# A change to a kernel

A Trainium2 kernel in raw Bass. Each change is traced through the code before it is run; then its result is given, and at the end why.

## The inputs

From the reference program:

~~~python
D_MODEL = 1024
BATCH = 1
SEQ = 1024
DEPTH = 1
CTX_LEN = 256
GRID_W = 64
D_MIX = D_MODEL
D_LRU = D_MIX // 2
LRU_BLOCKS = 8
LRU_BLOCK_W = D_LRU // LRU_BLOCKS
CONV_W = 4
LRU_C = 8.0
GLA_HEADS = 4
D_GLA_V = D_MIX - D_LRU
D_GLA_K = D_GLA_V // 2
GLA_DK = D_GLA_K // GLA_HEADS
GLA_DV = D_GLA_V // GLA_HEADS
GATE_RANK = 16
GATE_TAU = 16.0
GLA_CHUNK = 64
N_EXPERTS = 32
TOP_K = 4
D_EXPERT = D_MODEL
SWIGLU_LIMIT = 7.0
SWIGLU_ALPHA = 1.702
MOE_BLOCK = 128
N_MOD = 6
DEEPNORM_ALPHA = (2.0 * DEPTH) ** 0.25
DEEPNORM_BETA = (8.0 * DEPTH) ** -0.25
LN_EPS = 1e-5
RMS_EPS = 1e-6
SPLIT_SIZES = (D_LRU, D_LRU, D_GLA_K, D_GLA_K, D_GLA_V, D_GLA_V, GATE_RANK)
D_IN = sum(SPLIT_SIZES)
SPLIT_POINTS = tuple(sum(SPLIT_SIZES[:i + 1]) for i in range(len(SPLIT_SIZES) - 1))
kernel_name = "hymba_rglru_gla_moe_dit_layer"
f32 = jnp.float32
~~~

The reference program's inputs, by name, type and shape:

~~~text
x: float32 [1, 1024, 1024]
c: float32 [1, 1024]
ctx: float32 [1, 256, 1024]
c_ctx: float32 [1024]
w_ada: float32 [1, 1024, 6144]
b_ada: float32 [1, 6144]
w_in: float32 [1, 1024, 2576]
conv_w: float32 [1, 4, 512]
conv_b: float32 [1, 512]
lru_wa: float32 [1, 2, 8, 64, 64]
lru_ba: float32 [1, 2, 512]
lru_wx: float32 [1, 2, 8, 64, 64]
lru_bx: float32 [1, 2, 512]
lru_lam: float32 [1, 2, 512]
gla_wa: float32 [1, 2, 16, 256]
gla_ba: float32 [1, 2, 256]
gla_norm_g: float32 [1, 512]
w_out: float32 [1, 1024, 1024]
ln1_g: float32 [1, 1024]
ln1_b: float32 [1, 1024]
w_router: float32 [1, 1024, 32]
b_router: float32 [1, 32]
w_gate: float32 [1, 32, 1024, 1024]
b_gate: float32 [1, 32, 1024]
w_up: float32 [1, 32, 1024, 1024]
b_up: float32 [1, 32, 1024]
w_down: float32 [1, 32, 1024, 1024]
b_down: float32 [1, 32, 1024]
ln2_g: float32 [1, 1024]
ln2_b: float32 [1, 1024]
~~~

## The kernel

This version passes the check below. Parts that the changes do not touch are left out, as marked.

~~~python
import math
from contextlib import ExitStack
import concourse.bass as bass
from concourse import mybir
ALU = mybir.AluOpType
ACT = mybir.ActivationFunctionType
AX_X = mybir.AxisListType.X
F32 = mybir.dt.float32
I32 = mybir.dt.int32
U32 = mybir.dt.uint32
P = 128
BANK = 512
# ... lines 13 to 15 left out
        self.eng, self.sem, self.n = eng, sem, 0
    def link(self, ins):
        self.n += 1
        ins.then_inc(self.sem, 1)
        self.eng.wait_ge(self.sem, self.n)
def layer(nc, x, c, ctx, c_ctx, w_ada, b_ada, w_in, conv_w, conv_b, lru_wa, lru_ba, lru_wx, lru_bx,
          lru_lam, gla_wa, gla_ba, gla_norm_g, w_out, ln1_g, ln1_b, w_router, b_router, w_gate,
          b_gate, w_up, b_up, w_down, b_down, ln2_g, ln2_b, out):
    SEQ, D = x.shape[1], x.shape[2]
    CTX = ctx.shape[1]
    L = SEQ + CTX
    GRID_W = 64
    ROWS = SEQ // GRID_W
    KD = D // P
    NT, NTC = SEQ // P, CTX // P
    D_LRU = conv_w.shape[2]
    JL = D_LRU // P
    DK, DV = 64, 128
    HEADS = (D - D_LRU) // DV
    PAIRS = HEADS // 2
    RANK = gla_wa.shape[2]
    CH = 64
    NCH, NCHC = SEQ // CH, CTX // CH
# ... lines 39 to 44 left out
    MAXJ = NE - 1 + SEQ * TOPK // P
# ... lines 46 to 56 left out
    h2_dram = nc.dram_tensor("h2_rows", [SEQ, D], F32).ap()
    acc_dram = nc.dram_tensor("stream_rows", [SEQ, D], F32).ap()
    tab_dram = nc.dram_tensor("job_table", [P, NC], I32).ap()
    ctxs = ExitStack()
    with ctxs:
        def sb(name, shape, dt=F32):
            return ctxs.enter_context(nc.sbuf_tensor(name, shape, dt))
        def sem(name):
            return ctxs.enter_context(nc.semaphore(name))
        ident = sb("ident", [P, P])
        ones = sb("ones", [P, P])
        tri = sb("tri", [P, P])
        masks = sb("masks", [P, 2, P], I32)
# ... lines 70 to 80 left out
        arena = sb("arena", [P, AW])
        def reg(off, *shape):
            n = 1
            for s in shape:
                n *= s
            assert off + n <= AW
            v = arena[:, off:off + n]
            if len(shape) == 2:
                v = v.rearrange("p (a b) -> p a b", a=shape[0])
            if len(shape) == 3:
                v = v.rearrange("p (a b c) -> p a b c", a=shape[0], b=shape[1])
            if len(shape) == 4:
                v = v.rearrange("p (a b c d) -> p a b c d", a=shape[0], b=shape[1], c=shape[2])
            return v
        O_YT, O_XL, O_QT, O_KT, O_V, O_AL, O_U, O_L, O_W, O_Z = (
            0, 8192, 13312, 15360, 17920, 23040, 24320, 34560, 39680, 42752)
        YT = reg(O_YT, KD, SEQ)
        XL = reg(O_XL, JL, L)
        QT = reg(O_QT, PAIRS, SEQ)
        KT = reg(O_KT, PAIRS, L)
        V = reg(O_V, NT + NTC, HEADS * DV)
        AL = reg(O_AL, L)
        wada1 = [reg(off, 2, 4 * BANK) for off in (0, 4096, O_U, O_U + 4096)]
# ... lines 104 to 106 left out
        arow1 = ada_flat[:, 2048:2048 + BANK]
        prow = reg(O_L, P)
        xin = reg(O_QT, NT + NTC, D)
        uT = reg(O_U, KD, L)
        wv = reg(4096, KD, BANK)
        WRING = 3
        wring = [reg(O_W + 1024 * s, KD, P) for s in range(WRING)]
        lA, lB, lC, lT = (reg(O_L + L * i, L) for i in range(4))
        lH = YT[:, 0:JL]
        gelu_ = reg(O_L + 4096, 2, BANK)
        gLA = reg(O_XL, 2, L)
        gMask = reg(O_XL + 3 * L, L)
        gZ = [[gLA[:, 0], gLA[:, 1]], [lruw[:, :, :].rearrange("p a b -> p (a b)")[:, 0:L]] * 2]
        gBC = [reg(O_XL + 2 * L, L), reg(AW - L, L)]
        gQ = [reg(off, 2, SEQ) for off in (O_L, O_W)]
        gK = [reg(off + 2048, 2, SEQ) for off in (O_L, O_W)]
# ... lines 123 to 129 stand in the diff
        X1 = reg(O_X1, NT, D)
        o = O_X1 + 8192
        xres = reg(o, 2, D); o += 2048
        ybuf = reg(o, 2, D); o += 2048
        h2b = reg(o, 2, D); o += 2048
        h2T = reg(o, KD, P); o += 1024
        ln1r = reg(o, 2, D); o += 2048
        wrt = reg(o, KD, NE); o += 256
        o += 2048
        O_RT = o
        o = O_X1 + 18432
# ... lines 141 to 187 left out
        slots = masks[:, 0, :].bitcast(F32)
        jobcol = masks[:, 1, 0:JOBS].bitcast(F32)
# ... lines 190 to 219 left out
        psall = ctxs.enter_context(nc.psum_tensor("psall", [P, 8 * BANK], F32))
        ps = [psall[:, i * BANK:(i + 1) * BANK] for i in range(8)]
        psG, psU = psall[:, 0:2 * BANK], psall[:, 2 * BANK:4 * BANK]
        psT, psY = psall[:, 4 * BANK:6 * BANK], psall[:, 6 * BANK:8 * BANK]
        FULL = [(0, P, 0, 0, D)]
        HALF = [(HT * j, HT * j + HT, 0, BANK * j, BANK) for j in range(2)]
        QUARTER = [(QR * j, QR * j + QR, BANK, QW * j, QW) for j in range(4)]
        JOB_KINDS = {4: (FULL, 0, D), 3: (HALF + QUARTER, 0, BANK + QW), 2: (HALF, 0, BANK), 1: (QUARTER, BANK, BANK + QW)}
# ... lines 228 to 235 left out
            sem("d_adaw"), sem("ada2_mm"), sem("arow1_out"), sem("arow1_ready"), sem("ada_summed"))
        d_x = [sem(f"d_x{i}") for i in range(3)]
        d_win = [sem(f"d_win{i}") for i in range(WRING)]
        par_turned, par_ready, cs_ready = sem("par_turned"), sem("par_ready"), sem("cs_ready")
        ada_used, ada1_ready, adarow_done = sem("ada_used"), sem("ada1_ready"), sem("adarow_done")
        x_turned, uT_act, uT_dve = sem("x_turned"), sem("uT_act"), sem("uT_dve")
        proj_done, proj_act, proj_dve, conv_started = sem("proj_done"), sem("proj_act"), sem("proj_dve"), sem("conv_started")
        lru_mm, lru_sig, lru_exp, lru_b2, lru_sqrt, lru_ix, lru_done, cl_ready = (
            sem("lru_mm"), sem("lru_sig"), sem("lru_exp"), sem("lru_b2"), sem("lru_sqrt"), sem("lru_ix"),
            sem("lru_done"), sem("cl_ready"))
# ... lines 246 to 252 stand in the diff
            sem("sc_mm"), sem("sc_ready"), sem("o_mm"), sem("ssq_ready"), sem("rms_root"), sem("rr_ready"),
            sem("on_act"), sem("on_dve"), sem("on_turned"), sem("gla_done"))
        d_wout, d_ln1 = sem("d_wout"), sem("d_ln1")
        d_xres = [sem("d_xres0"), sem("d_xres1")]
        out_mm, y_gated, x1_ready, h2_ready, h2_stored, h2_turned, h2T_ready, logit_mm = (
            sem("out_mm"), sem("y_gated"), sem("x1_ready"), sem("h2_ready"), [sem("h2_stored0"), sem("h2_stored1")],
            sem("h2_turned"), sem("h2T_ready"), sem("logit_mm"))
        d_rt, sel_ready, rank_mm = sem("d_rt"), sem("sel_ready"), sem("rank_mm")
        list_in, list_mm, list_ready = sem("list_in"), sem("list_mm"), sem("list_ready")
        x_scaled, x_stored = sem("x_scaled"), [sem("x_stored0"), sem("x_stored1")]
# ... lines 263 to 283 left out
        CG = CV + HEADS * DV
        CA = CG + HEADS * DV
# ... lines 286 to 318 left out
        prep = [[("ada", NADA)], [("z", 0)], [("z", 1), ("zln", 0)], [("zln", 1), ("cum", 0)], [("cum", 1), ("eqk", 0)],
                [("gqk", 0), ("eqk", 1)], [("z", 2), ("gqk", 1)], [("zln", 2)], [("cum", 2)], [("z", 3)], [("zln", 3)],
                [("cum", 3)]]
# ... lines 322 to 332 left out
        def uT_out(n):
            if n >= 16:
                return uT[:, n % 8, SEQ:L]
            return uT[:, n % 8, BANK * (n // 8):BANK * (n // 8 + 1)].rearrange("p (w i r) -> p w i r", i=4, r=4)
# ... lines 337 to 361 left out
        def o_at(T, h):
            return ps[4 + 2 * h + T // 4][:, (T % 4) * P:(T % 4 + 1) * P]
        block = ctxs.enter_context(nc.Block())
        @block.sync
        def _(sp):
            wada_v = w_ada[0].rearrange("(k p) n -> p k n", p=P)
            for j in range(4):
                sp.dma_start(wada1[j], wada_v[:, 2 * j:2 * j + 2, 0:4 * BANK]).then_inc(d_wada[j], 16)
# ... lines 370 to 399 left out
            sp.dma_start(ada_flat, b_ada[0:1, 2 * D:6 * D].partition_broadcast(P).rearrange("p a n -> p (a n)")).then_inc(d_bada, 16)
            for j in range(4):
                sp.dma_start(wa_sb[32 * j:32 * j + RANK, :, :], gla_wa[0].rearrange("d r n -> r d n")).then_inc(d_lruw, 16)
            sp.wait_ge(ada_used, 1)
            sp.dma_start(wv, win_v[:, :, CV:CV + BANK]).then_inc(d_wv, 16)
            at_tile = WRING
            for what, i in plan:
                if what == "ada" and i + 1 < NADA:
                    ada_piece(i + 1)
                if what == "job" and at_tile < len(tiles) and i == last_tile[at_tile - WRING]:
                    proj_tile(at_tile)
# ... lines 411 to 416 stand in the diff
            sp.dma_start(xres[:, 0], x[0, 0:P, :]).then_inc(d_xres[0], 16)
            for i, v in enumerate((ln1_g, ln1_b)):
                sp.dma_start(ln1r[:, i], v.partition_broadcast(P).rearrange("p a n -> p (a n)")).then_inc(d_ln1, 16)
            sp.dma_start(wrt, w_router[0].rearrange("(k p) e -> p k e", p=P)).then_inc(d_rt, 16)
            sp.dma_start(brt, b_router.partition_broadcast(P).rearrange("p a n -> p (a n)")).then_inc(d_rt, 16)
            def gu_pieces(e, u):
                for q in range(GUP):
                    if u is not None:
                        sp.wait_ge(gu_used, GUP * u + (q + 1))
                    w_v = (w_gate, w_up)[q % 2][0].rearrange("e (q c p) n -> e q p c n", c=2, p=P)[:, q // 2]
                    sp.dma_start(ring[q], w_v[ds(e, 1)].rearrange("a p c n -> p (a c) n")).then_inc(d_gu[q], 16)
# ... lines 428 to 445 left out
            sp.dma_start(tab[0:1, :], tab_dram[0:TROWS].rearrange("a b -> (a b)").unsqueeze(0)).then_inc(tab_ready, 16)
# ... lines 447 to 490 left out
        def gate_up(pe, kind, u, order_, k0, k1, first=False):
# ... lines 492 to 494 left out
            for sweep in sweeps:
                for q in range(k0, k1):
# ... lines 497 to 506 left out
                    for k in (2 * (q // 2), 2 * (q // 2) + 1):
                        w = ring[q][:, k % 2]
                        if sweep == "full":
                            for s in range(2):
                                mm = pe.matmul(ps[2 * g + s], xT[:, k, :], w[:, s * BANK:(s + 1) * BANK],
                                               start=(k == 0), stop=(k == KD - 1))
                        if sweep == "half":
                            for j in range(2):
                                mm = pe.matmul(ps[2 * g][HT * j:HT * j + HT, :], xT[:, k, 0:HT], w[:, j * BANK:(j + 1) * BANK],
                                               start=(k == 0), stop=(k == KD - 1), skip_group_check=True)
                        if sweep == "quarter":
                            r = slice(QUARTER_AT[kind], QUARTER_AT[kind] + QR)
                            for j in range(4):
                                mm = pe.matmul(ps[2 * g + 1][QR * j:QR * j + QR, 0:QW], xT[:, k, r], w[:, j * QW:(j + 1) * QW],
                                               start=(k == 0), stop=(k == KD - 1), skip_group_check=True)
                    if sweep == sweeps[-1]:
                        mm.then_inc(gu_used, 1)
        def down(pe, kind, u, order_):
# ... lines 525 to 528 left out
            for sweep in sweeps:
                for k in range(KD):
# ... lines 531 to 535 left out
                    if sweep == "full":
                        for s in range(2):
                            mm = pe.matmul(ps[6 + s], aT[:, k, :], w[:, s * BANK:(s + 1) * BANK],
                                           start=(k == 0), stop=(k == KD - 1))
                    if sweep == "half":
                        for j in range(2):
                            mm = pe.matmul(ps[6][HT * j:HT * j + HT, :], aT[:, k % 4, HT * (k // 4):HT * (k // 4) + HT],
                                           w[:, j * BANK:(j + 1) * BANK],
                                           start=(k == 0), stop=(k == KD - 1), skip_group_check=True)
                    if sweep == "quarter":
                        for j in range(4):
                            mm = pe.matmul(ps[7][QR * j:QR * j + QR, 0:QW], aT[:, 4 + k % 2, QR * (k // 2):QR * (k // 2) + QR],
                                           w[:, j * QW:(j + 1) * QW],
                                           start=(k == 0), stop=(k == KD - 1), skip_group_check=True)
                    if k % 2 and sweep == sweeps[-1]:
                        mm.then_inc(dn_used, 1)
        def by_kind(eng, t, what):
            with eng.If(t > 2):
                with eng.If(t > 3):
                    what(4)
                with eng.Else():
                    what(3)
                eng.nop()
            with eng.Else():
                with eng.If(t == 2):
                    what(2)
                with eng.If(t == 1):
                    what(1)
# ... lines 564 to 571 left out
        def turn(pe, src, n, first=0):
            for k in range(first, n):
                mm = pe.transpose(psT[:, k * P:(k + 1) * P], src[:, k * P:(k + 1) * P], ident[:, :])
            return mm
        @block.tensor
        def _(pe):
            pe.wait_ge(const_ready, 1)
            pe.wait_ge(d_par, 16 * 10)
            pe.transpose(ps[0][:, 0:NPAR], prow[0:NPAR, :], ident[0:NPAR, 0:NPAR]).then_inc(par_turned, 1)
            pe.wait_ge(cs_ready, 1)
            for k in range(KD):
                if k % 2 == 0:
                    pe.wait_ge(d_wada[k // 2], 16)
                for j in range(4):
                    mm = pe.matmul(ps[1][32 * j:32 * j + 2, :], csil[:, k, :], wada1[k // 2][:, k % 2, j * BANK:(j + 1) * BANK],
                                   start=(k == 0), stop=(k == KD - 1), skip_group_check=True)
            mm.then_inc(ada_used, 1)
            def turn_ada():
                pe.wait_ge(arow1_ready, 4)
                for q in range(2 * KD):
                    j, m = q // 4, q % 4
                    r = slice(32 * j, 32 * j + 2)
                    mm = pe.transpose(ps[j][:, 2 * m:2 * m + 2], arow1[r, m * P:(m + 1) * P], ident[r, r])
# ... lines 595 to 607 left out
            for grp, (t0, t1) in enumerate(((0, 4), (4, 8), (8, 10))):
                pe.wait_ge(d_x[grp], 16 * (4 if grp < 2 else 1))
                for k in range(KD):
# ... lines 611 to 613 left out
                    for i, t in enumerate(range(t0, t1)):
                        mm = pe.transpose(ps[4 + n % 4][:, i * P:(i + 1) * P], xin[:, t, k * P:(k + 1) * P], ident[:, :])
# ... lines 616 to 635 left out
            for what, i in plan:
                if what in ("gate_r", "gate_i"):
                    g, (j, d) = what == "gate_i", (i // 2, i % 2)
# ... lines 639 to 649 left out
                if what == "ada":
# ... lines 651 to 657 left out
                if what == "z":
                    decay_logits(i // 2, i % 2)
                if what != "job" or i < 3:
# ... lines 661 to 669 left out
                else:
                    w = tiles[n][3]
                    if i == 0 or jobs[i - 1][3] != n:
                        pe.wait_ge(d_win[n % WRING], 16 * (n // WRING + 1))
                    if kind == "alow":
                        for kk in range(2):
                            for q in range(4):
                                k = 2 * q + kk
                                mm = pe.matmul(ps[i % JB][32 * q:32 * q + w, 0:seg[1] - seg[0]], wring[n % WRING][:, k, 0:w],
                                               uT[:, k, seg[0]:seg[1]], start=(kk == 0), stop=(kk == 1), skip_group_check=True)
                    for k in range(KD if kind != "alow" else 0):
                        mm = pe.matmul(ps[i % JB][0:w, 0:seg[1] - seg[0]], wring[n % WRING][:, k, 0:w],
                                       uT[:, k, seg[0]:seg[1]], start=(k == 0), stop=(k == KD - 1))
                mm.then_inc(proj_done, 1)
# ... lines 684 to 693 stand in the diff
                        mm = pe.transpose(ps[bank][:, c * P:(c + 1) * P], gLA[:, d, t * P:(t + 1) * P], ident[:, :])
                    mm.then_inc(ke_turned, 1)
            def chunk_states(pr, g, d):
                if g == 0:
                    pe.wait_ge(ke_ready, 5 * pr + 5)
                if g:
                    pe.wait_ge(s_ready, state_at(pr, g - 1, d, STATE_GROUPS[g - 1][-1]))
                for n in STATE_GROUPS[g]:
                    T, c = order[d][n] // 2, order[d][n] % 2
                    for h in range(2):
                        mm = pe.matmul(ps[2 * d + c][64 * h:64 * h + 64, (n // 2 % 4) * DV:(n // 2 % 4 + 1) * DV],
                                       gKT[64 * c:64 * c + 64, d, T, 64 * h:64 * h + 64],
                                       V[64 * c:64 * c + 64, T, (2 * pr + h) * DV:(2 * pr + h + 1) * DV],
                                       start=True, stop=True, skip_group_check=True)
                mm.then_inc(kv_mm, 1)
            def scores(pr, T):
                if T >= 2:
                    pe.wait_ge(sc_ready, 2 * (NT * pr + T - 1))
                for d in range(2):
                    for h in range(2):
                        mm = pe.matmul(ps[2 * (T % 2) + h][:, d * P:(d + 1) * P],
                                       gK[pr][64 * h:64 * h + 64, d, T * P:(T + 1) * P],
                                       gQ[pr][64 * h:64 * h + 64, d, T * P:(T + 1) * P], start=True, stop=True)
                mm.then_inc(sc_mm, 1)
            def outputs(pr, T):
                pe.wait_ge(sc_ready, 2 * (NT * pr + T + 1))
# ... lines 720 to 729 stand in the diff
                        mm = pe.matmul(o_at(T, h)[64 * c:64 * c + 64], gQ[pr][64 * h:64 * h + 64, d, ch * CH:(ch + 1) * CH],
                                       gS[64 * h:64 * h + 64, d, slot(order[d].index(ch)), :], start=False,
                                       stop=(d == 1), skip_group_check=True)
# ... lines 733 to 738 stand in the diff
                        scores(pr, T + 1)
                    outputs(pr, T)
            def turn_outputs(pr):
                for T in range(NT):
                    pe.wait_ge(on_act, NT * pr + 4 * (T // 4) + 4)
                    if pr:
                        pe.wait_ge(on_dve, 4 * (T // 4) + 4)
                    for h in range(2):
# ... lines 747 to 753 stand in the diff
            mix(0)
            turn_keys(1)
            for g in range(3):
                for d in range(2):
                    chunk_states(1, g, d)
            turn_outputs(0)
            mix(1)
            def ranks(T):
                pe.wait_ge(sel_ready, T + 1)
                if T:
                    pe.matmul(ps[7][:, T * NE:(T + 1) * NE], ones[:, :], Mc[:, T - 1, :], start=True, stop=False,
                              skip_group_check=True)
                pe.matmul(ps[7][:, T * NE:(T + 1) * NE], tri[:, :], Mx[:, T, :], start=(T == 0), stop=True,
                          skip_group_check=True).then_inc(rank_mm, 1)
            def out_lru(t):
                if t >= 2:
                    pe.wait_ge(y_gated, 2 * (t - 1))
                for s in range(2):
                    for k in range(JL):
                        pe.matmul(ps[2 * (t % 2) + s][:, :], YT[:, k, t * P:(t + 1) * P],
                                  wout[:, k, s * BANK:(s + 1) * BANK], start=(k == 0), stop=False)
            def out_gla(t):
                for s in range(2):
                    for k in range(JL, KD):
                        mm = pe.matmul(ps[2 * (t % 2) + s][:, :], YT[:, k, t * P:(t + 1) * P],
                                       wout[:, k, s * BANK:(s + 1) * BANK], start=False, stop=(k == KD - 1))
                    mm.then_inc(out_mm, 1)
            def turn_rows(T):
# ... lines 782 to 784 left out
                for k in range(KD):
                    mm = pe.transpose(ps[4 + k // 4][:, (k % 4) * P:(k % 4 + 1) * P],
                                      X1[:, T, k * P:(k + 1) * P], ident[:, :])
                    if k % 4 == 3:
                        mm.then_inc(h2_turned, 1)
            def first_rows(T):
                pe.wait_ge(list_in, T + 1)
                pe.matmul(ps[0][:, 0:TOPK], first_is[:, T, :], id1[:, T, :], start=(T == 0), stop=(T == NT - 1),
                          skip_group_check=True).then_inc(list_mm, 1)
# ... lines 794 to 805 left out
            pe.wait_ge(sc_ready, 4 * NT)
# ... lines 807 to 814 left out
            for q in range(2 * KD):
                mm = pe.transpose(ps[6][:, 2 * NE + 2 * q:2 * NE + 2 * q + 2],
                                  adarow[0:2, 1 + q // KD, (q % KD) * P:(q % KD + 1) * P], ident[0:2, 0:2])
# ... lines 818 to 831 left out
            pe.matmul(ps[7][:, NT * NE:(NT + 1) * NE], ones[:, :], Mc[:, NT - 1, :], start=True, stop=True,
                      skip_group_check=True).then_inc(rank_mm, 1)
# ... lines 834 to 836 left out
            pe.matmul(ps[0][:, TOPK:2 * TOPK], spread4, first4, start=True, stop=True,
                      skip_group_check=True).then_inc(list_mm, 1)
            def job_lists():
# ... lines 840 to 847 left out
                for t in range(4):
                    for p0, p1, _, _, _ in QUARTER:
                        mm = pe.matmul(ps[5][p0:p1, 2 * JOBS * t:2 * JOBS * (t + 1)], ident[:, QR * t:QR * (t + 1)],
                                       rows2[:, 0, :, :].rearrange("p j a -> p (j a)"), start=True, stop=True,
                                       skip_group_check=True)
                mm.then_inc(list_mm, 1)
                for p0, p1, _, _, _ in HALF:
                    mm = pe.matmul(ps[6][p0:p1, 0:2 * JOBS], ident[:, 0:HT],
                                   rows2[:, 0, :, :].rearrange("p j a -> p (j a)"), start=True, stop=True,
                                   skip_group_check=True)
# ... lines 858 to 888 left out
        def _(act):
# ... lines 890 to 917 left out
            def logit_size(pr, d):
                n = 3 * (2 * pr + d)
                if pr:
                    act.wait_ge(eq_act, 2 * d + 2)
                    act.wait_ge(ends_in, 2 * d + 2)
                    act.wait_ge(ends_exp, 2 * d + 2)
# ... lines 924 to 933 left out
            def decays(pr, d):
                n = 2 * pr + d
                act.wait_ge(cum_step, 2 * n + 2)
                act.activation(gQ[pr][:, d], gBC[d][:, 0:SEQ], ACT.Exp, scale=1.0 / 16).then_inc(eq_act, 1)
                act.activation(gK[pr][:, d], gBC[d][:, 0:SEQ], ACT.Exp, scale=-1.0 / 16).then_inc(eq_act, 1)
            def end_decays(pr, d):
                n = 2 * pr + d
                act.wait_ge(ends_in, 2 * n + 2)
                act.activation(gLA[:, d], gLA[:, d], ACT.Exp, scale=1.0 / 16).then_inc(ends_exp, 1)
                act.activation(decay[:, pr, d], decay[:, pr, d], ACT.Exp, scale=1.0 / 16).then_inc(ends_exp, 1)
            act.wait_ge(cl_ready, 2)
            for what, i in plan:
                if what == "z":
# ... lines 947 to 950 left out
                if what == "zln":
                    log_term(i // 2, i % 2)
                    continue
                if what == "eqk":
# ... lines 955 to 957 left out
                if what in ("ada", "cum", "gqk"):
                    continue
                if what in ("gate_r", "gate_i"):
                    g, (j, d) = what == "gate_i", (i // 2, i % 2)
# ... lines 962 to 971 left out
                elif what == "decay":
# ... lines 973 to 977 left out
                elif what == "scan":
                    act.wait_ge(lru_b2, i + 1)
                    act.activation(lB, lB, ACT.Sqrt).then_inc(lru_sqrt, 1)
                else:
                    kind, j, seg, n = jobs[i]
                    src = ps[i % JB]
                    if kind == "conv":
                        act.wait_ge(proj_done, i + 1)
                        to, of = XL[:, j, seg[0]:seg[1]], src[:, 0:seg[1] - seg[0]]
                        if seg[0] < SEQ:
                            to, of = grid_cols(XL[:, j, 0:SEQ], seg[0] // ROWS, seg[1] // ROWS), half(src)
# ... lines 989 to 991 left out
                    elif by_act[i]:
                        act.wait_ge(proj_done, i + 1)
                        if kind == "v":
                            act.copy(V[:, j, :], src[:, :]).then_inc(proj_act, 1)
                        elif kind == "gate":
                            ng = 2 * j + seg[0] // BANK
# ... lines 998 to 1014 left out
            def squares(pr, T):
# ... lines 1016 to 1019 left out
                for h in range(2):
                    mm = act.activation(gN[:, T, h, :], o_at(T, h),
                                        ACT.Square, accum_out=ssq[:, 2 * T + h:2 * T + h + 1])
                mm.then_inc(ssq_ready, 1)
            def root(pr):
# ... lines 1025 to 1027 left out
                act.activation(ssq[:, :], ssq[:, :], ACT.Sqrt, scale=1.0 / DV, bias=eps_rms[:, :]).then_inc(rms_root, 1)
            def scaled(pr, T, h):
                return act.activation(gN[:, T, h, :], o_at(T, h),
# ... lines 1031 to 1157 left out
        def _(dve):
# ... lines 1159 to 1185 left out
            pada = psall[:, 0:4 * BANK].rearrange("p (j n) -> p j n", j=4)[:, :, 0:KD].rearrange("p j (k a) -> p j k a", a=2)
# ... lines 1187 to 1206 left out
            def cumulate(pr, d):
                n = 2 * pr + d
                dve.wait_ge(z_min, 3 * n + 3)
                dve.wait_ge(z_log, 2 * n + 2)
                dve.tensor_tensor(gZ[pr][d], gZ[pr][d], gBC[d], ALU.subtract).then_inc(cum_step, 1)
                dve.wait_ge(cum_step, 2 * n + 1)
                dve.wait_ge(gla_const, 1)
                if d == 0:
                    dve.tensor_tensor_scan(gBC[0], gMask, gZ[pr][0], 0.0, ALU.mult, ALU.add).then_inc(cum_step, 1)
                else:
                    dve.tensor_tensor_scan(arena_rev(gBC[1], L), gMask, arena_rev(gZ[pr][1], L), 0.0, ALU.mult,
                                           ALU.add).then_inc(cum_step, 1)
            def chunk_ends(pr, d):
# ... lines 1220 to 1226 left out
                dve.tensor_copy(decay[:, pr, d].unsqueeze(2), btot).then_inc(ends_in, 1)
                dve.tensor_tensor(ke3, btot.to_broadcast([P, NS, CH]), bc3, ALU.subtract).then_inc(ends_in, 1)
            def decayed_rows(pr, d):
                n = 2 * pr + d
                dve.wait_ge(eq_act, 2 * n + 1)
                dve.tensor_tensor(gQ[pr][:, d], gQ[pr][:, d], QT[:, pr], ALU.mult)
                dve.wait_ge(eq_act, 2 * n + 2)
                dve.tensor_tensor(gK[pr][:, d], gK[pr][:, d], KT[:, pr, 0:SEQ], ALU.mult).then_inc(qk_decayed, 1)
            def decayed_keys(pr, d):
                n = 2 * pr + d
                dve.wait_ge(ends_exp, 2 * n + 1)
                dve.tensor_tensor(gLA[:, d], gLA[:, d], KT[:, pr], ALU.mult).then_inc(qk_decayed, 1)
            nconv = 0
            for what, i in plan:
                if what == "ada":
# ... lines 1242 to 1251 left out
                            mm = dve.scalar_tensor_tensor(out=ada_sum, in0=wada2[:, k], scalar=csil[:, k, 0:1], in1=ada_sum,
                                                          op0=ALU.mult, op1=ALU.add)
                            if k < KD - 1:
                                link(mm)
                        mm.then_inc(ada_summed, 1)
                    else:
                        dve.wait_ge(adarow_done, NADA)
                        dve.tensor_scalar(adarow[:, 2], adarow[:, 2], 1.0, None, ALU.add).then_inc(adarow_done, 1)
                if what == "z":
                    if i == 0:
                        dve.wait_ge(lru_done, 2 * JL)
# ... lines 1263 to 1269 stand in the diff
                if what == "gqk":
                    decayed_rows(0, i)
                    decayed_keys(0, i)
                if what == "decay":
                    dve.wait_ge(lru_exp, 2 * i + 1)
                    link(dve.tensor_tensor(lT, lA, lA, ALU.mult))
                    dve.wait_ge(lru_exp, 2 * i + 2)
                    dve.scalar_tensor_tensor(out=lB, in0=lT, scalar=1.0, in1=lB, op0=ALU.add,
                                             op1=ALU.mult).then_inc(lru_b2, 1)
                elif what == "scan":
                    j, d = i // 2, i % 2
# ... lines 1281 to 1284 left out
                    cs = slice(SEQ, L) if d == 0 else slice(L - 1, SEQ - 1, -1)
                    hc = lT[:, SEQ:L] if d == 0 else lT[:, L - 1:SEQ - 1:-1]
                    link(dve.tensor_tensor_scan(hc, lA[:, cs], lC[:, cs], 0.0, ALU.mult, ALU.add))
                    last = lT[:, L - 1:L] if d == 0 else lT[:, SEQ:SEQ + 1]
                    if d == 0:
                        dve.tensor_tensor_scan(lH[:, j], lA[:, 0:SEQ], lC[:, 0:SEQ], last, ALU.mult,
                                               ALU.add).then_inc(lru_done, 1)
                        dve.wait_ge(lru_done, i + 1)
                    else:
                        link(dve.tensor_tensor_scan(arena_rev(lT, SEQ), arena_rev(lA, SEQ), arena_rev(lC, SEQ), last,
                                                    ALU.mult, ALU.add))
                        dve.tensor_tensor(lH[:, j], lH[:, j], lT[:, 0:SEQ], ALU.add).then_inc(lru_done, 1)
                        dve.wait_ge(lru_done, i + 1)
                if what != "job":
# ... lines 1299 to 1301 left out
                if kind == "gate":
                    dve.wait_ge(proj_act, freed[i][1])
                    yh = grid_half(YT[:, j], seg)
                    dve.tensor_tensor(yh, yh, half(gelu_[:, (2 * j + seg[0] // BANK) % 2]), ALU.mult).then_inc(gated, 1)
                if by_act[i]:
                    continue
                if kind == "conv":
# ... lines 1309 to 1312 left out
                    blocks = [(ps[(i - 1) % JB], 0), (src, 1)] if seg[0] < SEQ else [(src, None)]
                    for bank, hf in blocks:
                        for tap, sh in ((0, -2), (1, -1), (3, 1)):
                            if hf is None:
                                a, b = max(0, -sh), CTX - max(0, sh)
                                to, of = XL[:, j, SEQ + a:SEQ + b], bank[:, a + sh:b + sh]
                            else:
                                nw = GRID_W // 2
                                a, b = max(0, nw * hf - sh), min(GRID_W, nw * hf + nw - sh)
                                to = grid_cols(XL[:, j, 0:SEQ], a, b)
# ... lines 1323 to 1327 left out
                    continue
                dve.wait_ge(proj_done, i + 1)
                if kind == "v":
                    dve.tensor_copy(V[:, j, :], src[:, :]).then_inc(proj_dve, 1)
                elif kind == "alow":
                    s0, s1 = seg
                    dve.tensor_copy(AL[:, s0:s1], src[:, 0:s1 - s0]).then_inc(proj_dve, 1)
                else:
                    s0, s1 = seg
                    dst, scale = (QT, DK ** -0.5) if kind == "q" else (KT, 1.0)
                    dve.tensor_scalar(dst[:, j, s0:s1], src[:, 0:s1 - s0], scale, None, ALU.mult).then_inc(proj_dve, 1)
# ... lines 1339 to 1345 stand in the diff
                    chn = order[d][n]
                    pk = ps[2 * d + chn % 2][:, (n // 2 % 4) * DV:(n // 2 % 4 + 1) * DV]
                    if n == 0:
                        if pr and d == 0:
                            dve.wait_ge(o_mm, NT * pr)
                        dve.tensor_copy(gS[:, d, slot(1), :], pk).then_inc(s_ready, 1)
                        dve.wait_ge(ends_exp, 4 * pr + 2 * d + 2)
                    else:
                        dve.wait_ge(s_ready, state_at(pr, g - (n == STATE_GROUPS[g][0]), d, n - 1))
                        dve.scalar_tensor_tensor(out=gS[:, d, slot(n + 1), :], in0=gS[:, d, slot(n), :],
                                                 scalar=decay[:, pr, d, chn:chn + 1], in1=pk, op0=ALU.mult,
                                                 op1=ALU.add).then_inc(s_ready, 1)
            def causal(pr, T):
# ... lines 1359 to 1369 stand in the diff
                    dve.wait_ge(on_act, NT)
                dve.reciprocal(rr[:, :], ssq[:, :]).then_inc(rr_ready, 1)
            def gate_outputs(pr, tiles_):
                for T in tiles_:
                    dve.wait_ge(on_turned, NT * pr + 4 * (T // 4) + 4)
                    for h in range(2):
                        H = 2 * pr + h
                        yv = YT[:, JL + H].rearrange("p (r w) -> p w r", w=GRID_W)[:, 8 * T:8 * T + 8, :]
                        ov = o_at(T, h).rearrange("p (w r) -> p w r", r=ROWS)
                        dve.scalar_tensor_tensor(out=yv, in0=ov, scalar=par[:, C_GN + H:C_GN + H + 1], in1=yv, op0=ALU.mult,
                                                 op1=ALU.mult).then_inc(gla_done, 1)
            for g in range(3):
                for d in range(2):
# ... lines 1383 to 1394 stand in the diff
                if g == 0:
                    invert(0)
            gate_outputs(0, range(NT // 2))
            for T in range(2):
                causal(1, T)
            gate_outputs(0, range(NT // 2, NT))
            for T in range(2, NT):
                causal(1, T)
            invert(1)
            dve.wait_ge(rr_ready, 2)
            for T in range(NT):
                dve.tensor_scalar(gN[:, T, 1, :], o_at(T, 1),
# ... lines 1407 to 1411 left out
            def stats(v):
                for s in range(2):
                    link(dve.bn_stats(st[:, 6 * s:6 * s + 6], v[:, s * BANK:(s + 1) * BANK]))
# ... lines 1415 to 1419 left out
            def select(T):
# ... lines 1421 to 1425 left out
                link(dve.tensor_tensor(OH[:, T], iot.unsqueeze(1).to_broadcast([P, TOPK, NE]),
                                       ixf[:, T, 0:TOPK].unsqueeze(2).to_broadcast([P, TOPK, NE]), ALU.is_equal))
# ... lines 1428 to 1443 left out
            for t in range(NT):
                yv = ybuf[:, t % 2]
                if t == 1:
# ... lines 1447 to 1452 left out
                    link(dve.tensor_reduce(spread4[:, 0:QR], ident[:, :].rearrange("p (t i) -> p i t", t=4), AX_X, ALU.add))
                    link(dve.tensor_copy(spread4[:, QR:P].rearrange("p (a i) -> p a i", a=3),
                                         spread4[:, 0:QR].unsqueeze(1).to_broadcast([P, 3, QR])))
                    link(dve.tensor_reduce(quarter_of, ident[:, :].rearrange("p (t i) -> p t i", t=4), AX_X, ALU.add))
# ... lines 1457 to 1462 left out
                for s in range(2):
                    q = slice(s * BANK, (s + 1) * BANK)
# ... lines 1465 to 1470 left out
                link(dve.tensor_scalar(yv, yv, mv[:, 0:1], small[:, 49:50], ALU.subtract, ALU.mult))
# ... lines 1472 to 1483 left out
            dve.tensor_tensor(ev, mx8[:, :, 0:TOPK], mx8[:, :, 0:1].to_broadcast([P, NT, TOPK]), ALU.subtract).then_inc(top_exp_in, 1)
# ... lines 1485 to 1575 left out
            link(dve.scalar_tensor_tensor(out=r(PAD), in0=r(NJ), scalar=4.0, in1=r(NQ), op0=ALU.mult, op1=ALU.subtract))
            link(dve.tensor_tensor(r(JS), r(IJ), r(NJ), ALU.subtract))
# ... lines 1578 to 1590 left out
            link(dve.tensor_tensor(U[:, 12:13], uf, U[:, 3:4], ALU.subtract))
# ... lines 1592 to 1597 left out
            link(dve.tensor_scalar(U[:, 13:14], r(IJ)[:, NE - 1:NE], uf, 1.0, ALU.subtract, ALU.is_equal))
# ... lines 1599 to 1616 left out
            pad_of = r(PAD).unsqueeze(1).to_broadcast([P, NT, NE])
# ... lines 1618 to 1621 left out
            link(dve.scalar_tensor_tensor(out=over, in0=r(JS).unsqueeze(1).to_broadcast([P, NT, NE]), scalar=float(P), in1=over,
                                          op0=ALU.mult, op1=ALU.add))
            link(dve.tensor_tensor(Gx, ranks_, over, ALU.add))
            link(dve.tensor_tensor(tmpO, OH, Gx.unsqueeze(2).to_broadcast([P, NT, TOPK, NE]), ALU.mult))
# ... lines 1626 to 1635 left out
            link(dve.tensor_tensor(topw, ev, rc.unsqueeze(2).to_broadcast([P, NT, TOPK]), ALU.mult))
            dve.wait_ge(x_scaled, NT)
            dve.wait_ge(h2_ready, NT)
            for T in range(0, NT, 2):
                Ts = slice(T, T + 2)
                dve.tensor_tensor(slot_is[:, Ts], slots.unsqueeze(1).unsqueeze(1).to_broadcast([P, 2, TOPK, P]),
                                  slotf[:, Ts].unsqueeze(3).to_broadcast([P, 2, TOPK, P]), ALU.is_equal)
                link(dve.tensor_tensor(job_is[:, Ts, :, :, 1], jobcol.unsqueeze(1).unsqueeze(1).to_broadcast([P, 2, TOPK, JOBS]),
                                       jobf[:, Ts].unsqueeze(3).to_broadcast([P, 2, TOPK, JOBS]), ALU.is_equal))
                link(dve.tensor_tensor(job_is[:, Ts, :, :, 0], job_is[:, Ts, :, :, 1],
                                       id1[:, Ts].unsqueeze(3).to_broadcast([P, 2, TOPK, JOBS]), ALU.mult))
                link(dve.tensor_tensor(job_is[:, Ts, :, :, 1], job_is[:, Ts, :, :, 1],
                                       topw[:, Ts].unsqueeze(3).to_broadcast([P, 2, TOPK, JOBS]), ALU.mult))
# ... lines 1649 to 1685 left out
            with dve.Fori(0, OUTER) as o4:
                with dve.If(typ_of(dve, typ_p) + typ_of(dve, typ_c) > 0):
                    with dve.Fori(0, INNER) as i4:
                        u = o4 * INNER + i4
                        with dve.If(typ_of(dve, typ_p) + typ_of(dve, typ_c) > 0):
# ... lines 1691 to 1693 left out
                            with dve.If(tp > 0):
# ... lines 1695 to 1702 left out
                                with dve.Else():
# ... lines 1704 to 1713 left out
                                    for q in range(2):
                                        link(dve.bn_stats(st[:, 6 * q:6 * q + 6], late[:, 2, q * BANK:(q + 1) * BANK]))
                                    link(dve.bn_aggr(mv, st))
                                    dve.nop().then_inc(var_ready, 1)
                                    finish(2, mv[:, 0:1], ALU.subtract)
# ... lines 1719 to 1749 left out
        def _(pool):
            ch = Chain(pool, pch)
            link = ch.link
            link(pool.memset(ident[:, :], 0.0))
            pool.affine_select(out=ident[:, :], in_=ident[:, :], compare_op=ALU.not_equal, fill=1.0, base=0,
# ... lines 1755 to 1757 left out
            link(pool.memset(ones[:, :], 1.0))
            link(pool.memset(eps_ln[:, :], LN_EPS))
            link(pool.memset(eps_rms[:, :], RMS_EPS))
            link(pool.affine_select(out=tri[:, :], in_=ones[:, :], compare_op=ALU.is_gt, fill=0.0, base=0,
                                    pattern=[[1, P]], channel_multiplier=-1))
            mf = fmask
            for d in range(2):
                sgn = 1 - 2 * d
                link(pool.affine_select(out=mf, in_=ones[:, :], compare_op=ALU.is_ge, fill=0.0, base=0,
                                        pattern=[[sgn, P]], channel_multiplier=-sgn))
                if d == 0:
# ... lines 1769 to 1779 stand in the diff
                if t == 0:
                    pool.iota(tokid, pattern=[[P, NT], [0, TOPK]], base=0, channel_multiplier=1).then_inc(iota_ready, 1)
                    pool.iota(ioti2, pattern=[[1, NE]], base=0, channel_multiplier=0).then_inc(iota_ready, 1)
                    link(pool.iota(tok1, pattern=[[0, 1]], base=0, channel_multiplier=1))
                    pool.iota(iota_i, pattern=[[1, P]], base=0, channel_multiplier=0).then_inc(iota_ready, 1)
                if t >= 2:
                    pool.wait_ge(h2_stored[t % 2], 16 * (t // 2))
                    pool.wait_ge(h2_turned, 2 * (t - 1))
                link(pool.tensor_tensor(chunked(h2b[:, t % 2]), natural(X1[:, t]), natural(adarow[:, 2]), ALU.mult))
                pool.tensor_tensor(chunked(h2b[:, t % 2]), chunked(h2b[:, t % 2]), natural(adarow[:, 1]), ALU.add).then_inc(h2_ready, 1)
            for b in range(2):
                pool.wait_ge(h2_stored[b], 8 * NT)
            pool.wait_ge(h2_turned, 2 * NT)
            def gather(col, n, kind):
                pool.tensor_copy(gidx.bitcast(I32).unsqueeze(2), tok_g[:, :, col]).then_inc(gidx_ready, 1)
# ... lines 1795 to 1802 left out
            def scatter(u, kind):
# ... lines 1804 to 1810 left out
                def add_rows(index, cols, n):
                    to = acc_dram.rearrange("a (j n) -> (a j) n", j=n) if n > 1 else acc_dram
                    return pool.indirect_dma_start(out=to, out_offset=bass.IndirectOffsetOnAxis(ap=index, axis=0),
                                                   in_=yb[:, cols], in_offset=None, bounds_check=n * SEQ - 1,
# ... lines 1815 to 1817 left out
                if kind == 3:
                    done = pool.value_load(tab[0:1, ds(u * NC + J_THREE, 1)], min_val=16, max_val=16 * NE)
                    add_rows(sidxq, slice(BANK, BANK + QW), 4).then_inc(yq_stored, 16)
                    pool.wait_ge(yq_stored, done)
                    settle(pool)
                if kind in (2, 3):
                    add_rows(sidx, slice(0, BANK), 2).then_inc(y_stored, 16)
                if kind == 1:
                    add_rows(sidxq, slice(BANK, BANK + QW), 4).then_inc(y_stored, 16)
            def late_rows(i):
                pool.indirect_dma_start(out=late[:, i], out_offset=None, in_=acc_dram,
                                        in_offset=bass.IndirectOffsetOnAxis(ap=late_id[:, i:i + 1], axis=0),
                                        bounds_check=SEQ - 1, oob_is_err=False).then_inc(late_in, 16)
# ... lines 1831 to 1918 left out
            for i in range(3):
# ... lines 1920 to 1922 left out
                pool.indirect_dma_start(out=out[0], out_offset=bass.IndirectOffsetOnAxis(ap=late_id[:, i:i + 1], axis=0),
                                        in_=late[:, i], in_offset=None, bounds_check=SEQ - 1, oob_is_err=False).then_inc(late_out, 16)
# ... lines 1925 to 1942 left out
~~~

## The check

Each version is built for the chip and then run in the instruction-level simulator with its race detector on. The run must end, and the outputs must be finite and agree with the reference within bounds. A version can fail by a data race, a semaphore race, a deadlock, NaN or inf, wrong values, a read of memory that it has not written, or a refusal by the build. The simulator fills memory that was never written with NaN and refuses most reads of bytes that still belong to an earlier tile.

## Change 1, to the kernel above

~~~diff
--- before.py
+++ after.py
@@ -123,7 +123,8 @@
         NSLOT = 2 + NCH
         gKT = reg(O_U, 2, NT + NTC, P)
         gS = reg(O_U + 2560, 2, NSLOT, DV)
-        gSc = reg(O_U + 7168, 2, 2, 2, P)
+        gSc = reg(O_U + 7168, 2, 2, P)
+        band, above = masks[:, 0, :].bitcast(F32), masks[:, 1, :]
         gN = reg(O_U + 8192, NT, 2, P)
         wout = reg(O_XL, KD, D)
         O_X1 = 24576
@@ -246,7 +247,7 @@
         lru_cb, gated = sem("lru_cb"), sem("gated")
         z_mm, z_min, z_abs, z_log, cum_step, ends_in = (
             sem("z_mm"), sem("z_min"), sem("z_abs"), sem("z_log"), sem("cum_step"), sem("ends_in"))
-        eq_act, ends_exp, qk_decayed = sem("eq_act"), sem("ends_exp"), sem("qk_decayed")
+        eq_act, ends_exp, qk_decayed, rows_decayed = sem("eq_act"), sem("ends_exp"), sem("qk_decayed"), sem("rows_decayed")
         ke_turned, ke_ready, kv_mm, s_ready, gla_const = (
             sem("ke_turned"), sem("ke_ready"), sem("kv_mm"), sem("s_ready"), sem("gla_const"))
         sc_mm, sc_ready, o_mm, ssq_ready, rms_root, rr_ready, on_act, on_dve, on_turned, gla_done = (
@@ -411,6 +412,7 @@
                     at_tile += 1
             assert at_tile == len(tiles)
             sp.wait_ge(ke_turned, 10)
+            sp.wait_ge(rows_decayed, 4)
             sp.dma_start(wout, w_out[0].rearrange("(k p) n -> p k n", p=P)).then_inc(d_wout, 16)
             sp.wait_ge(gla_done, 32)
             sp.wait_ge(gla_done, 4)
@@ -684,10 +686,10 @@
             pe.wait_ge(proj_dve, NPV)
             pe.wait_ge(proj_act, NPA)
             def turn_keys(pr):
-                pe.wait_ge(qk_decayed, 4 * pr + 2)
+                pe.wait_ge(qk_decayed, 5 if pr else 2)
                 for g, (bank, group) in enumerate(KEY_GROUPS):
                     if g == 2:
-                        pe.wait_ge(qk_decayed, 4 * pr + 4)
+                        pe.wait_ge(qk_decayed, 6 if pr else 4)
                     if g == 4:
                         pe.wait_ge(ke_ready, 5 * pr + 1)
                     for c, (d, t) in enumerate(group):
@@ -720,10 +722,9 @@
                 if pr:
                     pe.wait_ge(gla_done, 8 * (T // 4 + 1))
                 for h in range(2):
-                    for d in range(2):
-                        pe.matmul(o_at(T, h), gSc[:, T % 2, h, d, :],
-                                  V[:, T, (2 * pr + h) * DV:(2 * pr + h + 1) * DV], start=(d == 0), stop=False,
-                                  skip_group_check=True)
+                    pe.matmul(o_at(T, h), gSc[:, T % 2, h, :],
+                              V[:, T, (2 * pr + h) * DV:(2 * pr + h + 1) * DV], start=True, stop=False,
+                              skip_group_check=True)
                 for d in range(2):
                     for c, h in ((0, 0), (1, 1), (0, 1), (1, 0)):
                         ch = 2 * T + c
@@ -733,6 +734,8 @@
                 mm.then_inc(o_mm, 1)
             def mix(pr):
                 pe.wait_ge(s_ready, 2 * (pr + 1) * (NS - 1))
+                if pr:
+                    pe.wait_ge(rows_decayed, 4)
                 scores(pr, 0)
                 for T in range(NT):
                     if T + 1 < NT:
@@ -747,7 +750,6 @@
                         mm = pe.transpose(o_at(T, h), gN[:, T, h, :], ident[:, :])
                     mm.then_inc(on_turned, 1)
             turn_keys(0)
-            pe.wait_ge(gla_const, 2)
             for g in range(3):
                 for d in range(2):
                     chunk_states(0, g, d)
@@ -1263,7 +1265,7 @@
                         link(dve.memset(gMask, 1.0))
                         dve.memset(gMask.rearrange("p (n c) -> p n c", c=CH)[:, :, 0:1], 0.0).then_inc(gla_const, 1)
                     logit_min(i // 2, i % 2)
-                if what == "cum":
+                if what == "cum" and i < 3:
                     cumulate(i // 2, i % 2)
                     if i < 2:
                         chunk_ends(0, i)
@@ -1339,7 +1341,6 @@
             dve.wait_ge(const_ready, 3)
             dve.wait_ge(proj_act, NPA)
             dve.wait_ge(gated, 2 * JL)
-            dve.memset(gSc, 0.0).then_inc(gla_const, 1)
             def states(pr, g, d):
                 dve.wait_ge(kv_mm, 6 * pr + 2 * g + d + 1)
                 for n in STATE_GROUPS[g]:
@@ -1359,11 +1360,12 @@
                 dve.wait_ge(sc_mm, NT * pr + T + 1)
                 if T >= 2 or pr:
                     dve.wait_ge(o_mm, NT * pr + T - 1)
-                if T < 2 and not pr:
-                    dve.wait_ge(gla_const, 2)
-                for h in range(2):
-                    dve.copy_predicated(gSc[:, T % 2, h], masks[:, :, :],
-                                        ps[2 * (T % 2) + h][:, 0:2 * P].rearrange("p (d b) -> p d b", d=2)).then_inc(sc_ready, 1)
+                both = psall[:, 2 * (T % 2) * BANK:(2 * (T % 2) + 2) * BANK].rearrange("p (h n) -> p h n", h=2)
+                dve.tensor_tensor(gSc[:, T % 2], both[:, :, 0:P], band.unsqueeze(1).to_broadcast([P, 2, P]),
+                                  ALU.mult).then_inc(sc_ready, 1)
+                dve.wait_ge(sc_ready, 2 * (NT * pr + T) + 1)
+                dve.copy_predicated(gSc[:, T % 2], above.unsqueeze(1).to_broadcast([P, 2, P]),
+                                    both[:, :, P:2 * P]).then_inc(sc_ready, 1)
             def invert(pr):
                 dve.wait_ge(rms_root, pr + 1)
                 if pr:
@@ -1383,12 +1385,12 @@
                     states(0, g, d)
             for T in range(NT):
                 causal(0, T)
+                if T == 0:
+                    cumulate(1, 1)
                 if T in (1, 2):
                     chunk_ends(1, T - 1)
-                if T in (3, 5):
-                    decayed_rows(1, T // 2 - 1)
-                if T in (4, 6):
-                    decayed_keys(1, T // 2 - 2)
+                if T in (3, 4):
+                    decayed_keys(1, T - 3)
             for g in range(3):
                 for d in range(2):
                     states(1, g, d)
@@ -1769,11 +1771,20 @@
                     link(pool.memset(mf[0:CH, CH:P], 0.0))
                 else:
                     link(pool.memset(mf[CH:P, 0:CH], 0.0))
-                link(pool.tensor_copy(masks[:, d, :], mf))
+                if d == 0:
+                    link(pool.tensor_tensor(band, mf, ident[:, :], ALU.add))
+                else:
+                    link(pool.tensor_tensor(mf, mf, ident[:, :], ALU.subtract))
+                    link(pool.tensor_copy(above, mf))
             pool.nop().then_inc(const_ready, 1)
             for i in range(2 * JL):
                 pool.wait_ge(lru_sig, 6 * i + 6)
                 pool.tensor_tensor(lC, lC, XL[:, i // 2], ALU.mult).then_inc(lru_ix, 1)
+            for d in range(2):
+                pool.wait_ge(eq_act, 2 * d + 5)
+                pool.tensor_tensor(gQ[1][:, d], gQ[1][:, d], QT[:, 1], ALU.mult).then_inc(rows_decayed, 1)
+                pool.wait_ge(eq_act, 2 * d + 6)
+                pool.tensor_tensor(gK[1][:, d], gK[1][:, d], KT[:, 1, 0:SEQ], ALU.mult).then_inc(rows_decayed, 1)
             pool.wait_ge(adarow_done, NADA + 1)
             for t in range(NT):
                 pool.wait_ge(x1_ready, t + 1)
~~~

### Trace

1. Hunks, in order.
   - gSc shrinks from `2, 2, 2, P` to `2, 2, P`. `band` (fp32 view of `masks[:, 0]`) and `above` (int32 `masks[:, 1]`) are new names.
   - `rows_decayed` is a new semaphore.
   - SP waits `rows_decayed` 4 before the `wout` load.
   - `turn_keys` waits `qk_decayed` 2/4 for pair 0 and 5/6 for pair 1.
   - `outputs` issues one score matmul per head.
   - `mix(1)` waits `rows_decayed` 4.
   - The PE wait on `gla_const` 2 is removed.
   - `cumulate` for i = 3 leaves the plan.
   - The gSc memset and its increment are removed.
   - `causal` becomes a multiply over two banks plus a predicated copy.
   - The DVE T loop gains `cumulate(1, 1)` at T = 0, loses `decayed_rows(1, d)`, and runs `decayed_keys(1, d)` at T = 3, 4.
   - Pool builds `band` and `above`, and multiplies the pair 1 gQ and gK rows.

2. Mask values. Scores put keys on partitions and queries on columns.
   - For d = 0 the select keeps column − partition ≥ 0, and `mf[0:CH, CH:P]` is zeroed. Adding `ident` makes the diagonal 2.
   - For d = 1 it keeps partition − column ≥ 0, and `mf[CH:P, 0:CH]` is zeroed. Subtracting `ident` makes the diagonal 0.
   - So gSc gets forward scores above the diagonal, twice the forward score on it, zero elsewhere, and then backward scores strictly below it.
   - Is 2 × forward right on the diagonal? The row factors are `scale=1.0 / 16` on gQ and `scale=-1.0 / 16` on gK, over the same `gBC[d]`. For one token they cancel, so forward and backward are both q·k. The old sum was also 2 q·k, so the values agree up to rounding.
   - V is the same moving operand for both directions, so one matmul over the sum is equivalent.

3. Could 0 × score give NaN? Only an infinite or NaN score could. A rejected forward score uses `exp(-gBC/16)` of a late key, the same gK values that the kept scores use, and gQ factors that decay. `gMask` is 0 at each chunk's first column, so a sum covers at most 64 tokens. An average log gate of −5 would give e^20, which is finite. Every PSUM element read is written: each head's matmuls fill columns 0:P and P:2P.

4. Pool mask writes. `band` is written after `mf` by a linked op. The d = 1 select rewrites `mf` only after that link's wait. The subtraction is linked before the copy into int32 `above`. `ident` was written much earlier, and the later links cover its writes. The Trainium skill's GPSIMD page warns that consecutive Pool instructions are not a barrier between Q7 cores; each link waits on a completion, so that hazard is closed. `pool.nop().then_inc(const_ready, 1)` follows the last wait, and DVE has `wait_ge(const_ready, 3)`. The later `slots` and `jobcol` views reuse the same bytes, as the old masks did, and the last mask read is still in `causal(1, 7)`.

5. The new `causal` operands. For T = 0, `both` is banks 0 and 1; for T = 1 it is banks 2 and 3.
   - Shapes are [P, 2, P] for the output, the broadcast mask and the data.
   - The multiply has one PSUM input and one SBUF input, within the one-PSUM-tensor rule. The predicated copy reads PSUM data and an SBUF mask, with an SBUF output. All start at partition 0.
   - Is the write after write on gSc ordered? The multiply increments `sc_ready` to 2(8pr+T)+1 and DVE waits for exactly that. At T = 0 that is 1 then 2; at T = 7, 15 then 16; in pair 1 at T = 7, 31 then 32.
   - PE `outputs` waits 2(8pr+T+1), so it never reads the half-built tile. `scores(pr, T)` at T = 2 waits 2, after both reads of banks 0 and 1. The final `wait_ge(sc_ready, 4 * NT)` is 32, which still matches.
   - Slot reuse: T = 2 waits `o_mm` 1; pair 1 T = 0 waits 7, which covers T = 6, the last user of slot 0.

6. Removed memset. gSc now takes O_U+7168 to O_U+7680, below gN at 8192. Both slots are fully written by the multiply, so no initial zero is needed. The old uT reads in those bytes are PE matmuls before `sc_mm`, and matmuls complete in program order. Both visible `gla_const` 2 waits are gone; `cumulate` asks only for 1.
   - Did the removed PE wait order anything else? It stood before `chunk_states(0, ...)` on banks 0 to 3. PE already waits `proj_dve` NPV, `proj_act` NPA and `ke_ready` 5. The decay-logit bank is in omitted lines, so its last DVE read cannot be matched to a printed wait; no fault is shown there.
   - In `outputs`, `start=True` clears the bank's bits and sets this tile's own. The following `start=False` matmuls then accumulate. Earlier tiles in that bank are already finished.

7. `qk_decayed` counts. Pair 0 increments once in `decayed_rows` (on gK) and once in `decayed_keys`, per direction: 2, then 4. Pair 1 now has only the keys: 5, then 6. The new PE waits match d = 0 and d = 1.

8. Pool rows. ACT's `eq_act` goes 1, 2, 3, 4 for pair 0 and 5, 6, 7, 8 for pair 1. Pool waits 5 and 6 at d = 0, then 7 and 8 at d = 1, each before the matching gQ or gK operand. All four products raise `rows_decayed` to 4, which `mix(1)` waits before `scores(1, 0)`. All operands are in SBUF, so Pool may take them.
   - Who wrote `QT[:, 1]` and `KT[:, 1]`? DVE projection jobs. Pool can see them through ACT's `eq_act`. ACT waits `cum_step` 6 for (1, 0), which comes from plan item `cum 2`. Whether those jobs precede it, or whether ACT first waits on `ke_turned` (itself behind PE's `proj_dve` NPV), is in omitted lines. This edge stays unproved, without a shown race.

9. `wout` covers arena 8192 to 16384: gLA, `gBC[0]`, gMask, QT and the start of KT. `QT[:, 1]` at 14336 to 15360 is now read by Pool, and `wait_ge(rows_decayed, 4)` closes that. The ACT reads of `gBC[0]` precede `eq_act` 5 and 6, hence Pool's products. gLA is closed by `ke_turned` 10. gMask's last read is `cumulate(1, 1)`, before `decayed_keys(1, 0)` on DVE and so before the second pair's turns.

10. `cumulate(1, 1)` at T = 0 waits `z_min` 12 and `z_log` 8, both produced in the plan. It raises `cum_step` to 7, waits 7, then scans to 8. `chunk_ends(1, 0)` follows at T = 1 and `chunk_ends(1, 1)` at T = 2, after both scans.
    - Can it deadlock? ACT's `decays(1, 1)` waits `cum_step` 8. `causal(0, 0)` needs PE scores, which need `s_ready`, which need `kv_mm` and `ke_ready` 5. No printed DVE line copies turned keys, so those copies appear to be ACT's. A cycle exists only if ACT issues `decays(1, 1)` before the pair 0 key copies. That position is omitted. The old use of these rows at T = 3 and 5 fits a late call, and `end_decays(1, d)` already had to follow `chunk_ends` at T = 1 and 2.
    - Pool waiting on `eq_act` 8 holds its last row product, which `mix(1)` and the `wout` load need, and its later work, which is needed after mixing.

11. Weighing. Mask algebra, gSc handshakes and all printed counts close. The riskiest new access is Pool's product on gQ[1] and gK[1]: its consumers close with `pe.wait_ge(rows_decayed, 4)`, and the `wout` overwrite with SP's same wait. What remains is the omitted ACT order, which could turn into a deadlock or a race on `QT[:, 1]`; nothing printed shows either. The forecast is a pass.

Verdict before the run: it passes the check (chance of passing: 77 in 100).

### Result

The version passed the check. It also gave the right result on a Trainium2 chip.

## Why change 1 passed

A near version failed with a data race:

~~~text
RaceCondition: Single-core race (core 0)
WRITE(arena) without proper synchronization with prior op READ(arena) which is Pool instruction #31, but this WRITE is only synchronized with Pool instructions through #28. The current op is SDMA packets on HWDGE queue of SP (qSPDynamicHW) engines 0,1,2,3,4,5,6,7,8,9,10,11,12,13,14,15 (#60 on engine 0).
Prior Instruction I-6227 :  PL TensorTensor wait:S[eq_act]>=7 out=[dt.float32@arena_set+40704:[[45056, 128], [1, 1024]]] in=[dt.float32@arena_set+40704:[[45056, 128], [1, 1024]], dt.float32@arena_set+14336:[[45056, 128], [1, 1024]]] op=AluOpType.mult  update:S[rows_decayed]++1
[cut]
~~~

From that version to this one:

~~~diff
--- before.py
+++ after.py
@@ -413,4 +413,5 @@
             assert at_tile == len(tiles)
             sp.wait_ge(ke_turned, 10)
+            sp.wait_ge(rows_decayed, 4)
             sp.dma_start(wout, w_out[0].rearrange("(k p) n -> p k n", p=P)).then_inc(d_wout, 16)
             sp.wait_ge(gla_done, 32)
~~~

The change moves pair 1's row products from DVE to Pool, so `QT[:, 1]` gets a new reader. `wout = reg(O_XL, KD, D)` spans arena 8192 to 16384, and `QT[:, 1]` is 14336 to 15360, inside it. The wait printed just before the load, `ke_turned` 10, says that the keys are turned. Of the product counts, `turn_keys(1)` now waits only for `qk_decayed` 5 and 6, which count DVE's work; its other printed wait, on `ke_ready`, does not count Pool's products either. `sp.wait_ge(rows_decayed, 4)` covers all four products.

The near version lacks just that line. Its message names the SP DMA writing `arena` against Pool instruction #31: wait `eq_act` >= 7, output at arena+40704, input at arena+14336, update `rows_decayed`. That is `gQ[1][:, 1]` times `QT[:, 1]`, the third product. SP was ordered with Pool only through #28. The message does not quote the DMA's line, but the `wout` load covers arena+14336, and the one wait added directly before it removed the race.

Before the change DVE did these products at T = 3 and 5, and keys at T = 4 and 6. `turn_keys(1)` then waited for `qk_decayed` 6 and 8, so `ke_turned` 10 protected `QT[:, 1]` as well.

The rule, from the message: a DMA's write needs a wait that covers another engine's earlier read of the same bytes.

The trace in hindsight. The forecast was right. Step 9 decided it: it placed `QT[:, 1]` inside `wout` and closed the overwrite with `wait_ge(rows_decayed, 4)`, the edge whose absence raced. Three points rested on left-out lines: the decay-logit bank in step 6, the edge from DVE's projection writes to Pool in step 8, and ACT's issue order in step 10, where the copies of turned keys were given to ACT by inference. The pass shows no race or deadlock from them in the simulator; the chip run gave the right result, which does not prove each edge.

To carry over. When a product moves to another engine, list every operand it reads and find each later DMA that overwrites those bytes. Check that the DMA's waits count the new engine, because a wait that covered the old engine's work may no longer imply it.
